# A change to a kernel

A Trainium2 kernel in Tile. Each change is traced through the code before it is run; then its result is given, and at the end why.

## The inputs

From the reference program:

~~~python
D_MODEL = 1024
BATCH = 1
SEQ = 256
DEPTH = 1
DEC_BATCH = 1
DEC_SEQ = 256
PAST_LEN = 128
N_META = 16
GRID_W = 64
CONV_WIDTH = 512
CONV_GROUPS = 8
CONV_KERNEL = 3
N_HEADS = 8
N_KV_HEADS = 2
Q_PER_KV = N_HEADS // N_KV_HEADS
HEAD_DIM = 64
AXIS_DIM = HEAD_DIM // 2
ROPE_THETA = 10000.0
Q_BLOCK = 128
ATTN_WIDTH = N_HEADS * HEAD_DIM
KV_WIDTH = N_KV_HEADS * HEAD_DIM
MIX_WIDTH = CONV_WIDTH + ATTN_WIDTH
IN_WIDTH = 3 * CONV_WIDTH + ATTN_WIDTH + 2 * KV_WIDTH
IN_SPLITS = [CONV_WIDTH, 2 * CONV_WIDTH, 3 * CONV_WIDTH,
             3 * CONV_WIDTH + ATTN_WIDTH, 3 * CONV_WIDTH + ATTN_WIDTH + KV_WIDTH]
PEER_HEADS = 8
PEER_NKEYS = 128
PEER_EXPERTS = PEER_NKEYS * PEER_NKEYS
PEER_QDIM = 256
PEER_HALF = PEER_QDIM // 2
PEER_TOPK = 16
PEER_CHUNK = 256
EPS = 1e-6
kernel_name = 'hymba_conv_gqa_peer_encoder'
_drawn_inputs = setup_inputs
def setup_inputs(seed: int = 0) -> dict:
    key = jax.random.key(seed)
    ks = jax.random.split(key, 16)
    nrm = jax.random.normal
    f32 = jnp.float32
    return {
        'x_prompt': nrm(ks[0], (BATCH, SEQ, D_MODEL), f32),
        'x_sample': nrm(ks[1], (DEC_BATCH, DEC_SEQ, D_MODEL), f32),
        'meta_tokens': nrm(ks[2], (N_META, D_MODEL), f32),
        'norm_mix_g': 1.0 + 0.05 * nrm(ks[3], (DEPTH, D_MODEL), f32),
        'w_in': nrm(ks[4], (DEPTH, D_MODEL, IN_WIDTH), f32) * D_MODEL ** -0.5,
        'conv_w': nrm(ks[5], (DEPTH, CONV_KERNEL, CONV_WIDTH), f32) * CONV_KERNEL ** -0.5,
        'q_norm_g': 1.0 + 0.05 * nrm(ks[6], (DEPTH, HEAD_DIM), f32),
        'k_norm_g': 1.0 + 0.05 * nrm(ks[7], (DEPTH, HEAD_DIM), f32),
        'conv_out_g': 1.0 + 0.05 * nrm(ks[8], (DEPTH, CONV_WIDTH), f32),
        'attn_out_g': 1.0 + 0.05 * nrm(ks[9], (DEPTH, ATTN_WIDTH), f32),
        'w_out': nrm(ks[10], (DEPTH, MIX_WIDTH, D_MODEL), f32) * MIX_WIDTH ** -0.5,
        'norm_ffn_g': 1.0 + 0.05 * nrm(ks[11], (DEPTH, D_MODEL), f32),
        'peer_wq': nrm(ks[12], (DEPTH, D_MODEL, PEER_HEADS * PEER_QDIM), f32) * D_MODEL ** -0.5,
        'peer_subkeys': nrm(ks[13], (DEPTH, PEER_HEADS, 2, PEER_NKEYS, PEER_HALF), f32) * PEER_HALF ** -0.5,
        'peer_u': nrm(ks[14], (DEPTH, PEER_EXPERTS, D_MODEL), f32) * D_MODEL ** -0.5,
        'peer_v': nrm(ks[15], (DEPTH, PEER_EXPERTS, D_MODEL), f32) * 0.25,
    }
def setup_inputs(seed=0):
    import zlib
    import numpy as np
    out = dict(_drawn_inputs(seed))
    spreads = {}
    factors = {}
    for name, (base, spread) in spreads.items():
        noise = np.random.default_rng([zlib.crc32(name.encode()), seed]).standard_normal(out[name].shape)
        drawn = base * np.exp(spread * noise) if base else spread * noise
        out[name] = __import__('jax').numpy.asarray(drawn.astype(out[name].dtype))
    for name, factor in factors.items():
        out[name] = (out[name] * factor).astype(out[name].dtype)
    return out
~~~

## The kernel

This version passes the check below. Parts that the changes do not touch are left out, as marked.

~~~python
from contextlib import ExitStack
import concourse.bass as bass
import concourse.tile as tile
from concourse import mybir
from concourse.masks import make_identity
from concourse._compat import with_exitstack
F32 = mybir.dt.float32
F32R = mybir.dt.float32r
F16 = mybir.dt.float16
U32 = mybir.dt.uint32
AF = mybir.ActivationFunctionType
ALU = mybir.AluOpType
AX = mybir.AxisListType
PSUM = bass.MemoryType.PSUM
DRAM = bass.MemoryType.DRAM
P = 128
D = 1024
NC = 8
NT = 4
SEQ = 256
NM = 16
LK = NM + SEQ
EPS = 1e-6
NEG = -3.0e38
KTOP = 16
PH = 8
STARTS = [0, 16, 24, 29, 33, 36, 38, 40, 42, 43, 44, 45, 46, 47, 48, 49]
NCAND = 50
TD = 384
GSH = float(2 ** 14)
ST = 64
NST = TD // ST
JG = 8
OC = 8
RA = 56
RPH = 3
RPD = 3
HB = {"u": 2, "v": 3}
RB = {"u": 2, "v": 3}
GP2 = 0
GBUF = 5
GEND = 2
GLA = 2
WF = 3.0
@with_exitstack
def encoder_layer(ctx: ExitStack, tc: tile.TileContext, xp, xs_, meta, vec, w_in, w_out, wq,
                  skT, qkg, gffn, rope, iota16, dec, u_t, u_n, v_n, yp, ys, tap=None):
    nc = tc.nc
    act = nc.scalar
    dve = nc.vector
    pool = nc.gpsimd
    pe = nc.tensor
    if tap is None:
        tap = lambda *a: None
    def sb(name, bufs, side="left"):
        return tc.tile_pool(name=name, bufs=bufs, side=side, reuse_waits="tile")
    def ps(name, bufs):
        return tc.tile_pool(name=name, bufs=bufs, space=PSUM, reuse_waits="tile")
    cst = ctx.enter_context(sb("cst", 1))
    drm = ctx.enter_context(tc.tile_pool(name="drm", bufs=1, space=DRAM))
    h = cst.tile([P, NT, D], F32, name="h")
    def load_x(t):
        nc.sync.dma_start(h[:, t, :], (xp, xs_)[t // 2][(t % 2) * P:(t % 2 + 1) * P, :])
    load_x(0)
    ident = cst.tile([P, P], F32, name="ident")
    make_identity(nc, ident)
    ident16 = cst.tile([P, P], F16, name="ident16")
    dve.tensor_copy(ident16, ident)
    vecs = cst.tile([P, 36], F32, name="vecs")
    gmix = vecs[:, 0:8]
# ... lines 71 to 74 left out
    xg = cst.tile([P, D], F32, name="xg")
    mhalf = cst.tile([P, 16], F32, name="mhalf")
    pool.memset(mhalf, -0.5)
    NTD = TD // P
    T0 = NT - NTD
    def rms_scale(stats, src, col, tmp):
        act.activation(tmp, src, AF.Square, accum_out=stats[:, col:col + 1])
    def rsqrt(out, stats, n, scale):
        dve.tensor_scalar(stats, stats, scale, EPS, op0=ALU.mult, op1=ALU.add)
        pool.tensor_tensor(out, stats, mhalf[:stats.shape[0], :n], op=ALU.pow)
    def split_ps(hi, lo, psrc, g):
        act.activation(hi, psrc, AF.Copy, scale=g)
        dve.scalar_tensor_tensor(lo, psrc, g, hi.bitcast(F32), op0=ALU.mult, op1=ALU.subtract)
    with ExitStack() as p1:
        wp = p1.enter_context(sb("wp", 2))
        cat = p1.enter_context(sb("cat", 1))
        catT = [cat.tile([P, NC, 512], F32R, name=f"catT{i}") for i in range(2)]
# ... lines 92 to 97 left out
        def weights(src, s, eng, pool_=None):
            raw = wp.tile([P, NC, 256], F32, tag="wraw", name="wraw")
            eng.dma_start(raw, src[:, s])
            hi = wp.tile([P, NC, 256], F32R, tag="whi", name="whi")
            lo = wp.tile([P, NC, 256], F32R, tag="wlo", name="wlo")
            act.activation(hi, raw, AF.Copy)
            dve.tensor_tensor(lo, raw, hi.bitcast(F32), op=ALU.subtract)
            return hi, lo
        p1x = ExitStack()
        xtp = p1x.enter_context(sb("xtp", 1))
        xT = [xtp.tile([P, NC, 2, LK], F32R, name=f"xT{i}") for i in range(2)]
# ... lines 109 to 111 left out
        mt = tmp.tile([P, D], F32, tag="pr", name="mt", bufs=1)[:NM]
# ... lines 113 to 115 left out
        qg = one.tile([P, 4, 64], F32, name="qg")
        nc.sync.dma_start(qg, bass.AP(tensor=qkg.tensor, offset=qkg.offset, ap=[[0, P], [64, 4], [1, 64]]))
        rp = tmp.tile([P, 2, 2, 64], F32, tag="yn", name="rp")
        nc.sync.dma_start(rp, rope)
        def norm_x(t, ss):
            stat = tmp.tile([P, 1], F32, tag="stat", name="stat")
            rsqrt(stat, ss, 1, 1.0 / D)
            x = tmp.tile([P, D], F32, tag="xs", name="xs")
            dve.tensor_scalar(x, h[:, t, :], stat, None, op0=ALU.mult)
            return x
        def norm_T(dst, x, g):
            for c4 in range(2):
                pt = pst.tile([P, 4, P], F32, tag="tr", name="pt")
                for cc in range(4):
                    c = 4 * c4 + cc
                    pe.transpose(pt[:, cc, :], x[:, c * P:(c + 1) * P], ident)
                for cc in range(4):
                    c = 4 * c4 + cc
                    split_ps(dst(0, c), dst(1, c), pt[:, cc], g[:, c:c + 1])
        ss1 = tmp.tile([P, NT], F32, tag="ss1", name="ss1")
        for t in range(NT):
            sq = tmp.tile([P, D], F32, tag="sq", name="sq", bufs=1)
            rms_scale(ss1, h[:, t, :], t, sq)
            norm_T(lambda i, c: xT[i][:, c, t // 2, NM + (t % 2) * P:NM + (t % 2 + 1) * P], norm_x(t, ss1[:, t:t + 1]), gmix)
            if t == 1:
                mstat = one.tile([NM, 2], F32, name="mstat")
                sq = tmp.tile([P, D], F32, tag="sq", name="sq", bufs=1)
# ... lines 143 to 145 left out
                pm = pst.tile([P, NC, NM], F32, tag="tr", name="pm")
                for c in range(NC):
                    pe.transpose(pm[:, c, :], mt[:, c * P:(c + 1) * P], ident[:NM, :NM])
                mg = tmp.tile([P, NC, NM], F32, tag="kd", name="mg")
                dve.tensor_tensor(mg, pm, gmix[:, :, None].to_broadcast([P, NC, NM]), op=ALU.mult)
                for s in range(2):
                    act.activation(xT[0][:, :, s, 0:NM], mg, AF.Copy)
                    dve.tensor_tensor(xT[1][:, :, s, 0:NM], mg, xT[0][:, :, s, 0:NM].bitcast(F32), op=ALU.subtract)
        tap("xT0", xT[0].bitcast(F32))
        tap("xT1", xT[1].bitcast(F32))
        rt = one.tile([P, 2, 4, 64], F32, name="rt")
# ... lines 157 to 159 left out
        qT = one.tile([P, 4, 512], F32, tag="qT", name="qT")
        kT = one.tile([P, 2, 2, LK], F32, name="kT")
        v_sb = one.tile([P, NT, P], F32, name="v_sb")
        vm = one.tile([NM, P], F32, name="vm")
        vblk = one.tile([P, 8, 64], F32, name="vblk")
        pool.memset(vblk, 0.0)
        def mm3(out, st_, mv, lo_first=False):
            n = 0
            for c in range(NC):
                for a, b in ((0, 0), (0, 1), (1, 0)):
                    pe.matmul(out, st_(a, c), mv(b, c), start=(n == 0), stop=(n == 3 * NC - 1))
                    n += 1
        def normrope(pq, nh, qt, kind, name):
            n = nh * 64
            view = pq.rearrange("p (h d) -> p h d", d=64)
            sq = tmp.tile([P, D], F32, tag="sq", name="sq", bufs=1)
            act.activation(sq[:, :n], pq, AF.Square)
            stat = tmp.tile([P, 8], F32, tag="qst", name="qst")
            dve.tensor_reduce(stat[:, :nh], sq[:, :n].rearrange("p (h d) -> p h d", d=64), axis=AX.X, op=ALU.add)
            rsqrt(stat[:, 4:4 + nh], stat[:, :nh], nh, 1.0 / 64)
            a = tmp.tile([P, nh, 64], F32, tag="ra", name="ra")
            b = tmp.tile([P, nh, 64], F32, tag="rb", name="rb")
            dve.tensor_tensor(a, view, rt[:, qt:qt + 1, kind, :].to_broadcast([P, nh, 64]), op=ALU.mult)
            v5 = pq.rearrange("p (h a f d) -> p h a f d", a=2, f=2, d=16)
            b5 = b.rearrange("p h (a f d) -> p h a f d", a=2, f=2)
            s5 = rt[:, qt:qt + 1, kind + 1, :].rearrange("p o (a f d) -> p o a f d", a=2, f=2)
# ... lines 186 to 189 left out
            dve.tensor_tensor(a, a, stat[:, 4:4 + nh, None].to_broadcast([P, nh, 64]), op=ALU.mult)
            return a
        def k_T(a, rows, dst):
            pk = pst.tile([P, 2, P], F32, tag="tr", name="pk")
            for kv in range(2):
                kd = tmp.tile([P, 2, 64], F32, tag="kd", name="kd")
                dve.tensor_copy(kd[:rows], a[:rows, kv:kv + 1, :].to_broadcast([rows, 2, 64]))
                pe.transpose(pk[:, kv, :rows], kd[:rows].rearrange("p a d -> p (a d)"), ident[:rows, :rows])
            for d_ in dst:
                act.activation(d_, pk[:, :, :rows], AF.Copy)
        w2 = w_kv
        for t in (0, 1, -1, 2, 3):
            pk = psm.tile([P, 256], F32, tag="mm", name="pkv")
            if t < 0:
                mm3(pk, lambda a, c: xT[a][:, c, 0, 0:P], lambda b, c: w2[b][:, c, :])
                sq = tmp.tile([P, D], F32, tag="sq", name="sq", bufs=1)
                act.activation(sq[:NM, :P], pk[:NM, :P], AF.Square)
                stat = tmp.tile([P, 8], F32, tag="qst", name="qst")
                dve.tensor_reduce(stat[:NM, :2], sq[:NM, :P].rearrange("p (h d) -> p h d", d=64), axis=AX.X, op=ALU.add)
                rsqrt(stat[:NM, 4:6], stat[:NM, :2], 2, 1.0 / 64)
                a = tmp.tile([P, 4, 64], F32, tag="ra", name="ra")
# ... lines 211 to 213 left out
                k_T(a, NM, [kT[:, :, 0, 0:NM], kT[:, :, 1, 0:NM]])
                act.activation(vm, pk[:NM, P:256], AF.Copy)
                for hd in range(8):
                    nc.sync.dma_start(vblk[hd * NM:(hd + 1) * NM, hd, :], vm[:, (hd // 4) * 64:(hd // 4) * 64 + 64])
            else:
                s, qt = t // 2, t % 2
                mm3(pk, lambda a, c: xT[a][:, c, s, NM + qt * P:NM + (qt + 1) * P], lambda b, c: w2[b][:, c, :])
                a = normrope(pk[:, :P], 2, qt, 2, "k")
                k_T(a, P, [kT[:, :, s, NM + qt * P:NM + (qt + 1) * P]])
                act.activation(v_sb[:, t, :], pk[:, P:256], AF.Copy)
        for sl in range(2):
            hi, lo = weights(w_in, 1 + sl, nc.sync)
            w2 = (hi, lo)
            for t in range(NT):
                s, qt = t // 2, t % 2
                pq = psm.tile([P, 256], F32, tag="mm", name="pq")
                mm3(pq, lambda a, c: xT[a][:, c, s, NM + qt * P:NM + (qt + 1) * P], lambda b, c: w2[b][:, c, :])
                a = normrope(pq, 4, qt, 0, "q")
                pt = pst.tile([P, 2, P], F32, tag="tr", name="ptq")
                av = a.rearrange("p h d -> p (h d)")
                for i in range(2):
                    pe.transpose(pt[:, i, :], av[:, i * P:(i + 1) * P], ident)
                act.activation(qT[:, 2 * sl:2 * sl + 2, t * P:(t + 1) * P], pt, AF.Copy, scale=0.125)
        tap("qT", qT)
        tap("kT", kT)
        tap("vblk", vblk)
        def attention(t):
            s = t // 2
            pr = tmp.tile([P, 8, LK], F32, tag="pr", name="pr", bufs=1)
            sm = tmp.tile([P, 4, 8], F32, tag="sm", name="sm")
            pv = psv.tile([P, 8, 64], F32, tag="pv", name="pv")
            for hd in range(8):
                o = (hd % 2) * 64
                psc = pss.tile([P, LK], F32, tag="sc", name="psc")
                pe.matmul(psc, qT[o:o + 64, hd // 2, t * P:(t + 1) * P], kT[o:o + 64, hd // 4, s, :], start=True, stop=True)
                dve.tensor_reduce(sm[:, 1, hd:hd + 1], psc, axis=AX.X, op=ALU.max, negate=True)
                act.activation(pr[:, hd, :], psc, AF.Exp, bias=sm[:, 1, hd:hd + 1],
                               accum_out=sm[:, 2, hd:hd + 1])
            pmt = pst.tile([P, P], F32, tag="tr", name="pmt")
            prm = tmp.tile([P, 8, NM], F32, tag="prm", name="prm")
            dve.tensor_copy(prm, pr[:, :, 0:NM])
            pe.transpose(pmt, prm.rearrange("p h m -> p (h m)"), ident)
            pms = tmp.tile([P, P], F32, tag="pms", name="pms")
            act.activation(pms, pmt, AF.Copy)
            pe.matmul(pv.rearrange("p h d -> p (h d)"), pms, vblk.rearrange("p h d -> p (h d)"),
                      start=True, stop=False, skip_group_check=True)
            for h2 in range(4):
                pt = pst.tile([P, 2, 2, P], F32, tag="tr", name="ptp")
                for a in range(2):
                    for b in range(2):
                        pe.transpose(pt[:, a, b, :], pr[:, 2 * h2 + a, NM + b * P:NM + (b + 1) * P], ident)
                pT = tmp.tile([P, 2, 2, P], F32, tag="pT", name="pT")
                act.activation(pT, pt, AF.Copy)
                for b in range(2):
                    for a in range(2):
                        hd = 2 * h2 + a
                        kv = hd // 4
                        pe.matmul(pv[:, hd, :], pT[:, a, b, :], v_sb[:, 2 * s + b, kv * 64:(kv + 1) * 64],
                                  start=False, stop=(b == 1), skip_group_check=True)
            return pv, sm
        def attention_out(t, pv, sm):
            sq = tmp.tile([P, D], F32, tag="sq", name="sq", bufs=1)
            act.activation(sq[:, :512], pv, AF.Square)
            st2 = tmp.tile([P, 4, 8], F32, tag="st2", name="st2")
            dve.tensor_reduce(st2[:, 0], sq[:, :512].rearrange("p (h d) -> p h d", d=64), axis=AX.X, op=ALU.add)
            dve.reciprocal(st2[:, 1], sm[:, 2])
            dve.tensor_tensor(st2[:, 0], st2[:, 0], st2[:, 1], op=ALU.mult)
            dve.tensor_tensor(st2[:, 0], st2[:, 0], st2[:, 1], op=ALU.mult)
            rsqrt(st2[:, 2], st2[:, 0], 8, 1.0 / 64)
            dve.tensor_tensor(st2[:, 3], st2[:, 2], st2[:, 1], op=ALU.mult)
            yn = tmp.tile([P, 8, 64], F32, tag="yn", name="yn")
            dve.tensor_tensor(yn, pv, st2[:, 3, :, None].to_broadcast([P, 8, 64]), op=ALU.mult)
            pt = pst.tile([P, 4, P], F32, tag="tr", name="pty")
            ynf = yn.rearrange("p h d -> p (h d)")
            for i in range(4):
                pe.transpose(pt[:, i, :], ynf[:, i * P:(i + 1) * P], ident)
            for i in range(4):
                split_ps(catT[0][:, 4 + i, t * P:(t + 1) * P], catT[1][:, 4 + i, t * P:(t + 1) * P], pt[:, i, :], ag[:, i:i + 1])
        ones_b = one.tile([P, 2], F32, name="ones_b")
# ... lines 293 to 295 left out
        ycv = one.tile([P, 4, 512], F32, name="ycv")
        cst_ps = []
        wsl = {}
        def conv_w(n):
            sl = n // 2
            if sl not in wsl:
                wsl[sl] = weights(w_in, 3 + sl, nc.sync)
            return wsl[sl], (n % 2) * P
        def conv_chunk(i):
            cb = []
            for which in range(3):
                w2, o = conv_w(3 * i + which)
                for s in range(2):
                    n = 258 if which < 2 else 256
                    pc = psm.tile([P, 258], F32, tag="mm", name="pc")
                    mm3(pc[:, :n], lambda a, c: w2[a][:, c, o:o + P], lambda b, c: xT[b][:, c, s, LK - n:LK])
                    if which == 0:
                        cs = tmp.tile([P, 258], F32, tag="cs", name="cs")
                        act.activation(cs, pc, AF.Copy)
                        cb.append(cs)
                    elif which == 1:
                        u = tmp.tile([P, 258], F32, tag="u", name="u")
                        dve.tensor_tensor(u[:, 0:257], pc[:, 1:258], cb[s][:, 1:258], op=ALU.mult)
                        pool.memset(u[:, 257:258], 0.0)
                        y = tmp.tile([P, 256], F32, tag="cy", name="cy")
                        act.activation(y, u[:, 1:257], AF.Copy, scale=cw[:, i, 1:2])
                        dve.scalar_tensor_tensor(y, u[:, 0:256], cw[:, i, 0:1], y, op0=ALU.mult, op1=ALU.add)
                        dve.scalar_tensor_tensor(y, u[:, 2:258], cw[:, i, 2:3], y, op0=ALU.mult, op1=ALU.add)
                        cb[s] = y
                    else:
                        dve.tensor_tensor(ycv[:, i, s * SEQ:(s + 1) * SEQ], pc[:, :256], cb[s], op=ALU.mult)
        sel = one.tile([2, 2, 64], F32, name="sel")
        dve.tensor_copy(sel, ident[0:2, 0:2, None].to_broadcast([2, 2, 64]))
        def conv_norm(i):
            sq = tmp.tile([P, D], F32, tag="sq", name="sq", bufs=1)
            act.activation(sq[:, :512], ycv[:, i, :], AF.Square)
            pc = pst.tile([P, NT, 2], F32, tag="tr", name="pcs")
            for t in range(NT):
                pe.matmul(pc[:, t, :], sq[:, t * P:(t + 1) * P], ones_b, start=True, stop=True)
            cstat = tmp.tile([P, 2, NT, 2], F32, tag="cstat", name="cstat")
            dve.tensor_scalar(cstat[:, 0], pc, 1.0 / 64, EPS, op0=ALU.mult, op1=ALU.add)
            pool.tensor_tensor(cstat[:, 1], cstat[:, 0], mhalf[:, 0:8].rearrange("p (t a) -> p t a", a=2), op=ALU.pow)
            pcr = pst.tile([2, NT, P], F32, tag="tr", name="pcr")
            for t in range(NT):
                pe.transpose(pcr[:, t, :], cstat[:, 1, t, :], ident)
            crT = tmp.tile([2, 512], F32, tag="crT", name="crT", bufs=1)
            act.activation(crT, pcr.rearrange("p t q -> p (t q)"), AF.Copy)
            pb = pst.tile([P, 512], F32, tag="tr", name="pb")
            pe.matmul(pb, sel.rearrange("p a d -> p (a d)"), crT, start=True, stop=True)
            yn = tmp.tile([P, 512], F32, tag="yn", name="cyn")
            dve.scalar_tensor_tensor(yn, pb, cg[:, i:i + 1], ycv[:, i, :], op0=ALU.mult, op1=ALU.mult)
            act.activation(catT[0][:, i, :], yn, AF.Copy)
            dve.tensor_tensor(catT[1][:, i, :], yn, catT[0][:, i, :].bitcast(F32), op=ALU.subtract)
        for i in range(4):
            o = attention(i)
            if i:
                conv_norm(i - 1)
            conv_chunk(i)
            attention_out(i, *o)
        conv_norm(3)
        tap("catT0", catT[0].bitcast(F32))
        tap("catT1", catT[1].bitcast(F32))
        p1x.close()
        ss2 = one.tile([P, NT, 4], F32, name="ss2")
        for sl in range(4):
            w2 = weights(w_out, sl, nc.sync)
            for t in range(NT):
                po = psm.tile([P, 256], F32, tag="mm", name="po")
                mm3(po, lambda a, c: catT[a][:, c, t * P:(t + 1) * P], lambda b, c: w2[b][:, c, :])
                hs = h[:, t, sl * 256:(sl + 1) * 256]
                dve.tensor_tensor(hs, po, hs, op=ALU.add)
                sq = tmp.tile([P, D], F32, tag="sq", name="sq", bufs=1)
                act.activation(sq[:, :256], hs, AF.Square, accum_out=ss2[:, t, sl:sl + 1])
        tap("h", h)
        gf = one.tile([P, D], F32, tag="qT", name="gf")
# ... lines 371 to 374 left out
        xn0 = [xz.tile([P, NC, P], F32R, name=f"xz{i}") for i in range(2)]
        xf = [xnp.tile([P, NC, TD], F32R, name=f"xn{i}") for i in range(2)]
        for t in range(NT):
            sst = tmp.tile([P, 2], F32, tag="sst", name="sst")
            dve.tensor_reduce(sst[:, 0:1], ss2[:, t], axis=AX.X, op=ALU.add)
            rsqrt(sst[:, 1:2], sst[:, 0:1], 1, 1.0 / D)
            x = xg if t < T0 else tmp.tile([P, D], F32, tag="xs", name="xs")
            dve.scalar_tensor_tensor(x, h[:, t, :], sst[:, 1:2], gf, op0=ALU.mult, op1=ALU.mult)
            for c4 in range(2):
                pt = pst.tile([P, 4, P], F32, tag="tr", name="pt")
                for cc in range(4):
                    c = 4 * c4 + cc
                    pe.transpose(pt[:, cc, :], x[:, c * P:(c + 1) * P], ident)
                sl = slice(4 * c4, 4 * c4 + 4)
                o = (t - T0) * P
                hi, lo = (xn0[i][:, sl, :] if t < T0 else xf[i][:, sl, o:o + P] for i in range(2))
                act.activation(hi, pt, AF.Copy)
                dve.tensor_tensor(lo, pt, hi.bitcast(F32), op=ALU.subtract)
    selp = ctx.enter_context(sb("sel", 1))
    gate_all = selp.tile([P, NT, P], F32, name="gate_all")
    idx_i = selp.tile([P, NT, P], F16, name="idx_i")
    idx_j = selp.tile([P, NT, P], F16, name="idx_j")
    eidx = selp.tile([P, P], U32, name="eidx")
    pS = ctx.enter_context(ps("pS", 2))
    upool = ctx.enter_context(sb("upool", 2))
    apool = ctx.enter_context(sb("apool", 3))
    gdram = drm.tile([NST, P, P, ST], F32, name="gdram")
    rdram = drm.tile([P, RA, TD], F32, name="rdram")
    pe_mark = [None]
    def table(pool_, raw, j, kind, src):
        if j // 2 not in raw:
            r = pool_.tile([P, 2, D], F32, tag=kind + "raw", name=kind + "raw", bufs=RB[kind])
            nc.sync.dma_start(r, src[:, (j // 2) * 2:(j // 2) * 2 + 2])
            raw[j // 2] = r
        r = raw[j // 2][:, j % 2, :]
        hi = pool_.tile([P, D], F32R, tag=kind + "hi", name=kind + "hi", bufs=HB[kind])
        lo = pool_.tile([P, D], F32R, tag=kind + "lo", name=kind + "lo", bufs=HB[kind])
        act.activation(hi, r, AF.Copy)
        dve.tensor_tensor(lo, r, hi.bitcast(F32), op=ALU.subtract)
        return hi, lo
    uraw = {}
    def s_block(j):
        w2 = table(upool, uraw, j, "u", u_t)
        p = pS.tile([P, TD], F32, tag="S", name="pSj")
        n = 0
        for c in range(NC):
            for a, b in ((0, 0), (0, 1), (1, 0)):
                i = pe.matmul(p, w2[a][:, c * P:(c + 1) * P], xf[b][:, c, :], start=(n == 0), stop=(n == 3 * NC - 1))
                n += 1
        pe_mark[0] = i
        gl = apool.tile([P, TD], F32, tag="gl", name="gl")
        act.activation(gl, p, AF.Gelu)
        return gl
    ra_next = [0]
    def ra_block():
        j = ra_next[0]
        ra_next[0] += 1
        gl = s_block(j)
        act.dma_start(rdram[:, j, :], gl)
    GB = 16
    g_state = dict(u=0, v=0)
    pending = []
    def gather_issue():
        u, v = g_state["u"], g_state["v"]
        if u < P and u < v + 2 * GB:
            kind, k = "u", u
        elif v < P:
            kind, k = "v", v
        else:
            return
        g_state[kind] += 1
        r = ga.tile([P, D], F32, tag="g", name="grow")
        i = pool.indirect_dma_start(out=r, out_offset=None, in_=(u_n if kind == "u" else v_n),
                                    in_offset=bass.IndirectOffsetOnAxis(ap=eidx[:, k:k + 1], axis=0))
        if pe_mark[0] is not None:
            tc.add_manual_dep(i.ins, pe_mark[0].ins.name,
                              mybir.DependencyInfo(mybir.DependencyClass.Sync, mybir.DependencyReason.DATA),
                              reason="pace")
        pending.append((kind, k, r))
    def gather_use(n, after=None):
        for _ in range(min(n, len(pending))):
            kind, k, r = pending.pop(0)
            if kind == "u":
                i = dve.scalar_tensor_tensor(r, r, 1.0, xg, op0=ALU.mult, op1=ALU.mult, accum_out=dots[:, k:k + 1])
            else:
                i = dve.scalar_tensor_tensor(h[:, 0, :], r, aw[:, k:k + 1], h[:, 0, :], op0=ALU.mult, op1=ALU.add)
            if after is not None:
                tc.add_manual_dep(i.ins, after.ins.name,
                                  mybir.DependencyInfo(mybir.DependencyClass.NoSync, mybir.DependencyReason.DATA),
                                  reason="order")
            if kind == "u" and k % GB == GB - 1:
                sl = slice(k - GB + 1, k + 1)
                act.activation(aw[:, sl], dots[:, sl], AF.Gelu)
                dve.tensor_tensor(aw[:, sl], aw[:, sl], gate_all[:, 0, sl], op=ALU.mult)
    with ExitStack() as p2:
        psq = p2.enter_context(ps("psq", 2))
        psn = p2.enter_context(ps("psn", 2))
        psg = p2.enter_context(ps("psg", 2))
        with ExitStack() as p2a:
            tk = p2a.enter_context(sb("tk", 1))
            t2 = p2a.enter_context(sb("t2", 2))
            sk = tk.tile([P, 16, P], F32, name="sk")
            act.dma_start(sk, skT)
            dc = tk.tile([P, 3, 16, 16], F16, name="dc")
            act.dma_start(dc, dec)
            sv = tk.tile([P, NT, 16, KTOP], F32, name="sv")
            si = tk.tile([P, NT, 16, KTOP], U32, name="si")
            cv = tk.tile([P, NT, PH, KTOP], F32, name="cv")
            cp = tk.tile([P, NT, PH, KTOP], U32, name="cp")
            gs = tk.tile([P, NT, PH], F32, name="gs")
            scores = [tk.tile([P, NTD, P], F32, name=f"sc{i}") for i in range(16)]
            def top16(vals, idxs, src, n, tag):
                dve.max(vals[:, 0:8], src)
                dve.max_index(idxs[:, 0:8], vals[:, 0:8], src)
                s2 = t2.tile([P, n], F32, tag=tag, name=tag)
                dve.match_replace(s2, vals[:, 0:8], src, NEG)
                dve.max(vals[:, 8:16], s2)
                dve.max_index(idxs[:, 8:16], vals[:, 8:16], s2)
            def keys_top(hd, t):
                for hp in (2 * hd, 2 * hd + 1):
                    top16(sv[:, t, hp], si[:, t, hp], scores[hp][:, t - T0, :], P, "s2")
            def pairs_top(hd, ta, tb):
                n_t = tb - ta
                cd = t2.tile([P, NT, NCAND], F32, tag="cd", name="cd")[:, :n_t]
                s0 = sv[:, ta:tb, 2 * hd, :]
                s1 = sv[:, ta:tb, 2 * hd + 1, :]
                for a in range(5):
                    n = 16 // (a + 1)
                    o = STARTS[a]
                    dve.tensor_tensor(cd[:, :, o:o + n], s0[:, :, a:a + 1].to_broadcast([P, n_t, n]), s1[:, :, 0:n], op=ALU.add)
                dve.tensor_tensor(cd[:, :, 36:42].rearrange("p t (a b) -> p t a b", b=2),
                                  s0[:, :, 5:8, None].to_broadcast([P, n_t, 3, 2]),
                                  s1[:, :, None, 0:2].to_broadcast([P, n_t, 3, 2]), op=ALU.add)
                dve.tensor_tensor(cd[:, :, 42:50], s0[:, :, 8:16], s1[:, :, 0:1].to_broadcast([P, n_t, 8]), op=ALU.add)
                for t in range(ta, tb):
                    top16(cv[:, t, hd], cp[:, t, hd], cd[:, t - ta], NCAND, "c2")
            def gates(t):
                ge_ = gate_all[:, t].rearrange("p (h k) -> p h k", k=KTOP)
                dve.tensor_tensor(ge_, cv[:, t], cv[:, t, :, 0:1].to_broadcast([P, PH, KTOP]), op=ALU.subtract)
                act.activation(gate_all[:, t], gate_all[:, t], AF.Exp)
                dve.tensor_reduce(gs[:, t], ge_, axis=AX.X, op=ALU.add)
                dve.reciprocal(gs[:, t], gs[:, t])
                dve.tensor_tensor(ge_, ge_, gs[:, t, :, None].to_broadcast([P, PH, KTOP]), op=ALU.mult)
            def lookup(mask, tab2, out):
                w = t2.tile([P, PH, 16, 16], F16, tag="lk", name="lk", bufs=1)
                if tab2 is None:
                    dve.tensor_tensor(w.rearrange("p h a k -> p h (a k)"), mask.rearrange("p h a k -> p h (a k)"),
                                      dc[:, 1:2].rearrange("p o a k -> p o (a k)").to_broadcast([P, PH, 256]), op=ALU.mult)
                else:
                    dve.tensor_tensor(w.rearrange("p h a (k r) -> p (h a) k r", r=2),
                                      mask.rearrange("p h a (k r) -> p (h a) k r", r=2),
                                      tab2.rearrange("p h a r -> p (h a) r")[:, :, None, :].to_broadcast([P, PH * 16, 8, 2]),
                                      op=ALU.mult)
                n = 8
                while n > 1:
                    dve.tensor_tensor(w[:, :, 0:n, :], w[:, :, 0:n, :], w[:, :, n:2 * n, :], op=ALU.add)
                    n //= 2
                dve.tensor_tensor(out, w[:, :, 0, :], w[:, :, 1, :], op=ALU.add)
            def decode(t):
                s16 = t2.tile([P, 16, KTOP], F16, tag="s16", name="s16", bufs=1)
                dve.tensor_copy(s16, si[:, t])
                c16 = t2.tile([P, PH, KTOP], F16, tag="c16", name="c16", bufs=1)
                dve.tensor_copy(c16, cp[:, t])
                s4 = s16.rearrange("p (h q) k -> p h q k", q=2)
                di = t2.tile([P, PH, KTOP, 2], F16, tag="di", name="di", bufs=1)
                dj = t2.tile([P, PH, KTOP, 2], F16, tag="dj", name="dj", bufs=1)
# ... lines 541 to 544 left out
                mk = t2.tile([P, PH, 16, 16], F16, tag="mk", name="mk", bufs=1)
# ... lines 546 to 548 left out
                b16 = t2.tile([P, PH, KTOP], F16, tag="b16", name="b16", bufs=1)
                lookup(mk, None, b16)
                dve.tensor_tensor(b16, c16, b16, op=ALU.subtract)
                mk2 = t2.tile([P, PH, 16, 16], F16, tag="mk", name="mk2", bufs=1)
                dve.tensor_tensor(mk2, b16[:, :, None, :].to_broadcast([P, PH, 16, 16]),
                                  dc[:, 2:3].to_broadcast([P, PH, 16, 16]), op=ALU.is_equal)
                lookup(mk2, dj, idx_j[:, t].rearrange("p (h k) -> p h k", k=KTOP))
                if t < T0:
                    dve.scalar_tensor_tensor(eidx, idx_i[:, t], 128.0, idx_j[:, t], op0=ALU.mult, op1=ALU.add)
            with sb("wp2", 2) as wp:
                for hd in range(PH):
                    raw = wp.tile([P, NC, 256], F32, tag="wraw", name="qraw")
                    nc.sync.dma_start(raw, wq[:, hd])
                    hi = wp.tile([P, NC, 256], F32R, tag="whi", name="qhi")
                    lo = wp.tile([P, NC, 256], F32R, tag="wlo", name="qlo")
                    act.activation(hi, raw, AF.Copy)
                    dve.tensor_tensor(lo, raw, hi.bitcast(F32), op=ALU.subtract)
                    w2 = (hi, lo)
                    p0 = psg.tile([P, 256], F32, tag="g", name="p0")
                    n = 0
                    for c in range(NC):
                        for a, b in ((0, 0), (0, 1), (1, 0)):
                            pe.matmul(p0, xn0[a][:, c, :], w2[b][:, c, :], start=(n == 0), stop=(n == 3 * NC - 1))
                            n += 1
                    q0 = t2.tile([P, 256], F32, tag="q0", name="q0", bufs=1)
                    act.activation(q0, p0, AF.Copy)
                    p0t = psg.tile([P, 2, P], F32, tag="g", name="p0t")
                    for pp in range(2):
                        pe.transpose(p0t[:, pp, :], q0[:, pp * P:(pp + 1) * P], ident)
                    q0t = t2.tile([P, 2, P], F32, tag="q0t", name="q0t", bufs=1)
                    act.activation(q0t, p0t, AF.Copy)
                    p0s = psg.tile([P, 2, P], F32, tag="g", name="p0s")
                    for pp in range(2):
                        pe.matmul(p0s[:, pp, :], q0t[:, pp, :], sk[:, 2 * hd + pp, :], start=True, stop=True)
                    for pp in range(2):
                        top16(sv[:, 0, 2 * hd + pp], si[:, 0, 2 * hd + pp], p0s[:, pp, :], P, "s2")
                    pairs_top(hd, 0, T0)
                    for pp in range(2):
                        hp = 2 * hd + pp
                        pq = psq.tile([P, TD], F32, tag="q", name="pqq")
                        n = 0
                        for c in range(NC):
                            for a, b in ((0, 0), (0, 1), (1, 0)):
                                pe.matmul(pq, w2[a][:, c, pp * P:(pp + 1) * P], xf[b][:, c, :], start=(n == 0), stop=(n == 3 * NC - 1))
                                n += 1
                        qs = t2.tile([P, TD], F32, tag="qs", name="qs")
                        act.activation(qs, pq, AF.Copy)
                        pn = psn.tile([P, NTD, P], F32, tag="n", name="pn")
                        for t in range(NTD):
                            pe.matmul(pn[:, t, :], qs[:, t * P:(t + 1) * P], sk[:, hp, :], start=True, stop=True)
                        act.activation(scores[hp], pn, AF.Copy)
                ra_block()
                ra_block()
            xzp.__exit__(None, None, None)
            ga = ctx.enter_context(sb("ga", GBUF, "right"))
            dots = ga.tile([P, P], F32, name="dots", bufs=1)
            aw = ga.tile([P, P], F32, name="aw", bufs=1)
            for hd in range(PH):
                for t in range(T0, NT):
                    keys_top(hd, t)
                pairs_top(hd, T0, NT)
                for q in range(RPH):
                    ra_block()
                    if GP2 and q % GP2 == 0:
                        gather_use(1)
                        gather_issue()
            for t in range(T0, NT):
                gates(t)
            for t in (1, 2, 3, 0):
                if t < T0:
                    gates(t)
                decode(t)
# ... lines 621 to 628 left out
        io = og.tile([P, P], F16, name="io")
        act.dma_start(io, iota16)
        iv = io.rearrange("p (a r) -> p a r", r=2)
        v4 = lambda x: x.rearrange("p t (a r) -> p t a r", r=2)
        ra0 = ra_next[0]
        for s in range(NST):
            t = T0 + (s * ST) // P
            if (s * ST) % P == 0:
                pi = psn.tile([P, 2, P], F16, tag="n", name="pi")
                pe.transpose(pi[:, 0, :], idx_i[:, t], ident16)
                pe.transpose(pi[:, 1, :], idx_j[:, t], ident16)
                pg = psq.tile([P, P], F32, tag="q", name="pg")
                pe.transpose(pg, gate_all[:, t], ident)
                glf = og.tile([P, P], F32, tag="glf", name="glf", bufs=2)
                dup = og.tile([P, 4, P, 2], F16, tag="dup", name="dup", bufs=2)
# ... lines 644 to 648 left out
            gst = oh.tile([P, P, ST], F32, tag="gst", name="gst")
            for o in range(ST // OC):
                t0 = (s * ST) % P + o * OC
                oi = oh.tile([P, OC, P], F16, tag="oi", name="oi")
                oj = oh.tile([P, OC, P], F16, tag="oj", name="oj")
                gh = oh.tile([P, OC, P], F16, tag="gh", name="gh")
                gl = oh.tile([P, OC, P], F16, tag="gl16", name="gl16")
                sl4 = lambda k: dup[:, k, t0:t0 + OC, None, :].to_broadcast([P, OC, 64, 2])
                ib = iv[:, None, :, :].to_broadcast([P, OC, 64, 2])
                dve.tensor_tensor(v4(oi), sl4(0), ib, op=ALU.is_equal)
                dve.tensor_tensor(v4(oj), sl4(1), ib, op=ALU.is_equal)
                dve.tensor_tensor(v4(gh), v4(oj), sl4(2), op=ALU.mult)
                if (o % 4) < GLA:
                    for q in range(OC):
                        act.activation(gl[:, q, :], oj[:, q, :], AF.Copy, scale=glf[:, t0 + q:t0 + q + 1])
                else:
                    dve.tensor_tensor(v4(gl), v4(oj), sl4(3), op=ALU.mult)
                for q in range(OC // 4):
                    pg = psg.tile([P, 4, P], F32, tag="g", name="pgm")
                    for r in range(4):
                        k = 4 * q + r
                        pe.matmul(pg[:, r, :], oi[:, k, :], gh[:, k, :], start=True, stop=False)
                        pe.matmul(pg[:, r, :], oi[:, k, :], gl[:, k, :], start=False, stop=True)
                    tt = o * OC + 4 * q
                    act.activation(gst[:, :, tt:tt + 4].rearrange("p j t -> p t j"), pg, AF.Copy, scale=1.0 / GSH)
                want = ra0 + (RA - ra0) * (s * (ST // OC) + o + 1) // (NST * (ST // OC))
                while ra_next[0] < want:
                    ra_block()
                    if GP2 and ra_next[0] % GP2 == 0:
                        gather_use(1)
                        gather_issue()
            nc.sync.dma_start(gdram[s], gst)
    vp = ctx.enter_context(sb("vp", 2))
    gp = ctx.enter_context(sb("gp", 2))
    pacc = ctx.enter_context(ps("pacc", 1))
    acc = [[pacc.tile([P, 512], F32, name=f"acc{t}_{q}") for q in range(2)] for t in range(NTD)]
    vraw = {}
    vn3 = v_n.rearrange("(i j) d -> i j d", j=P)
    nra = RA // JG
    fresh = list(range(nra, P // JG))
    ra_g = list(range(nra))
    gorder = []
    while fresh or ra_g:
        k = -(-len(fresh) // (len(ra_g) + 1))
        for _ in range(k):
            gorder.append(fresh.pop(0))
        if ra_g:
            gorder.append(ra_g.pop(0))
    order = [g * JG + jj for g in gorder for jj in range(JG)]
    gls = {}
# ... lines 699 to 701 left out
    def prep(n):
        while ahead[0] < min(n, P):
            j = order[ahead[0]]
            ahead[0] += 1
            if j < RA:
                if j % 4 == 0:
                    r = gp.tile([P, 4, TD], F32, tag="rin", name="rin")
                    nc.sync.dma_start(r, rdram[:, j:j + 4, :])
                    rin[j // 4] = r
                gls[j] = rin[j // 4][:, j % 4, :]
            else:
                gls[j] = s_block(j)
# ... lines 714 to 716 left out
    total = 2 * P - g_state["u"] - g_state["v"]
    weight = [1.0 if j < RA else WF for j in order]
    wsum = sum(weight[:P - GEND])
    for step in range(P):
        j = order[step]
        g = j // JG
        if step % JG == 0:
            gt = gp.tile([P, NST, JG, ST], F32, tag="gt", name="gt")
# ... lines 725 to 728 left out
        v2 = table(vp, vraw, j, "v", vn3)
        gl = gls.pop(j)
        a = vp.tile([P, TD], F32, tag="a", name="a", bufs=2)
        dve.tensor_tensor(a.rearrange("p (s t) -> p s t", t=ST), gl.rearrange("p (s t) -> p s t", t=ST), gt[:, :, j % JG, :], op=ALU.mult)
        ah = vp.tile([P, TD], F32R, tag="ah", name="ah", bufs=3)
        al = vp.tile([P, TD], F32R, tag="al", name="al", bufs=3)
        act.activation(ah, a, AF.Copy)
        last_dve = dve.tensor_tensor(al, a, ah.bitcast(F32), op=ALU.subtract)
        first, last = step == 0, step == P - 1
        for t in range(NTD):
            for n, (x, y) in enumerate(((ah, 0), (ah, 1), (al, 0))):
                for q in range(2):
                    i = pe.matmul(acc[t][q], x[:, t * P:(t + 1) * P], v2[y][:, q * 512:(q + 1) * 512],
                                  start=first and n == 0, stop=last and n == 2, skip_group_check=True)
        pe_mark[0] = i
# ... lines 744 to 751 left out
        for _ in range(n):
# ... lines 753 to 766 left out
    def vecT(a):
        return a.reshape(-1, P).T
# ... lines 769 to 774 left out
    def wl(a):
        return c(a.reshape(NC, P, -1, 256).transpose(1, 2, 0, 3))
# ... lines 777 to 803 left out
def kernel(**inputs):
# ... lines 805 to 809 left out
    for name, a in layout(**inputs).items():
        a = np.ascontiguousarray(a)
        arrays["in_" + name] = a
        args[name] = nc.dram_tensor("in_" + name, a.shape, mybir.dt.from_np(a.dtype), kind="ExternalInput").ap()
    for name in ("yp", "ys"):
        args[name] = nc.dram_tensor("out_" + name, (SEQ, D), F32, kind="ExternalOutput").ap()
# ... lines 816 to 820 left out
~~~

## The check

Each version is built for the chip and then run in the instruction-level simulator with its race detector on. The run must end, and the outputs must be finite and agree with the reference within bounds. A version can fail by a data race, a semaphore race, a deadlock, NaN or inf, wrong values, a read of memory that it has not written, or a refusal by the build. The simulator fills memory that was never written with NaN and refuses most reads of bytes that still belong to an earlier tile. Tile gives a tile its slot at its first write; tiles of one tag take their slots in the order in which the code first writes them, while other ready work may be reordered; a deadlock over slots is found when the kernel is built.

## Change 1, to the kernel above

~~~diff
--- before.py
+++ after.py
@@ -32,7 +32,7 @@
 NST = TD // ST
 JG = 8
 OC = 8
-RA = 56
+RA = 64
 RPH = 3
 RPD = 3
 HB = {"u": 2, "v": 3}
@@ -40,7 +40,7 @@
 GP2 = 0
 GBUF = 5
 GEND = 2
-GLA = 2
+GLA = 1
 WF = 3.0
 @with_exitstack
 def encoder_layer(ctx: ExitStack, tc: tile.TileContext, xp, xs_, meta, vec, w_in, w_out, wq,
@@ -281,6 +281,8 @@
             dve.tensor_tensor(st2[:, 0], st2[:, 0], st2[:, 1], op=ALU.mult)
             rsqrt(st2[:, 2], st2[:, 0], 8, 1.0 / 64)
             dve.tensor_tensor(st2[:, 3], st2[:, 2], st2[:, 1], op=ALU.mult)
+            return pv, st2
+        def attention_fin(t, pv, st2):
             yn = tmp.tile([P, 8, 64], F32, tag="yn", name="yn")
             dve.tensor_tensor(yn, pv, st2[:, 3, :, None].to_broadcast([P, 8, 64]), op=ALU.mult)
             pt = pst.tile([P, 4, P], F32, tag="tr", name="pty")
@@ -335,6 +337,8 @@
             cstat = tmp.tile([P, 2, NT, 2], F32, tag="cstat", name="cstat")
             dve.tensor_scalar(cstat[:, 0], pc, 1.0 / 64, EPS, op0=ALU.mult, op1=ALU.add)
             pool.tensor_tensor(cstat[:, 1], cstat[:, 0], mhalf[:, 0:8].rearrange("p (t a) -> p t a", a=2), op=ALU.pow)
+            return cstat
+        def conv_fin(i, cstat):
             pcr = pst.tile([2, NT, P], F32, tag="tr", name="pcr")
             for t in range(NT):
                 pe.transpose(pcr[:, t, :], cstat[:, 1, t, :], ident)
@@ -346,13 +350,16 @@
             dve.scalar_tensor_tensor(yn, pb, cg[:, i:i + 1], ycv[:, i, :], op0=ALU.mult, op1=ALU.mult)
             act.activation(catT[0][:, i, :], yn, AF.Copy)
             dve.tensor_tensor(catT[1][:, i, :], yn, catT[0][:, i, :].bitcast(F32), op=ALU.subtract)
+        cs_ = ys_ = None
         for i in range(4):
             o = attention(i)
             if i:
-                conv_norm(i - 1)
+                conv_fin(i - 1, cs_)
+            ys_ = attention_out(i, *o)
             conv_chunk(i)
-            attention_out(i, *o)
-        conv_norm(3)
+            attention_fin(i, *ys_)
+            cs_ = conv_norm(i)
+        conv_fin(3, cs_)
         tap("catT0", catT[0].bitcast(F32))
         tap("catT1", catT[1].bitcast(F32))
         p1x.close()
@@ -555,6 +562,39 @@
                 lookup(mk2, dj, idx_j[:, t].rearrange("p (h k) -> p h k", k=KTOP))
                 if t < T0:
                     dve.scalar_tensor_tensor(eidx, idx_i[:, t], 128.0, idx_j[:, t], op0=ALU.mult, op1=ALU.add)
+            later = []
+            def late(n):
+                for _ in range(min(n, len(later))):
+                    later.pop(0)()
+            def q_proj(hp, w2, pp):
+                pq = psq.tile([P, TD], F32, tag="q", name="pqq")
+                n = 0
+                for c in range(NC):
+                    for a, b in ((0, 0), (0, 1), (1, 0)):
+                        pe.matmul(pq, w2[a][:, c, pp * P:(pp + 1) * P], xf[b][:, c, :], start=(n == 0), stop=(n == 3 * NC - 1))
+                        n += 1
+                qs = t2.tile([P, TD], F32, tag="qs", name="qs")
+                act.activation(qs, pq, AF.Copy)
+                later.append(lambda: key_scores(hp, qs))
+            def key_scores(hp, qs):
+                pn = psn.tile([P, NTD, P], F32, tag="n", name="pn")
+                for t in range(NTD):
+                    pe.matmul(pn[:, t, :], qs[:, t * P:(t + 1) * P], sk[:, hp, :], start=True, stop=True)
+                act.activation(scores[hp], pn, AF.Copy)
+            def tile0_T(q0, hd):
+                p0t = psg.tile([P, 2, P], F32, tag="g", name="p0t")
+                for pp in range(2):
+                    pe.transpose(p0t[:, pp, :], q0[:, pp * P:(pp + 1) * P], ident)
+                q0t = t2.tile([P, 2, P], F32, tag="q0t", name="q0t", bufs=1)
+                act.activation(q0t, p0t, AF.Copy)
+                later.append(lambda: tile0_scores(q0t, hd))
+            def tile0_scores(q0t, hd):
+                p0s = psg.tile([P, 2, P], F32, tag="g", name="p0s")
+                for pp in range(2):
+                    pe.matmul(p0s[:, pp, :], q0t[:, pp, :], sk[:, 2 * hd + pp, :], start=True, stop=True)
+                for pp in range(2):
+                    top16(sv[:, 0, 2 * hd + pp], si[:, 0, 2 * hd + pp], p0s[:, pp, :], P, "s2")
+                pairs_top(hd, 0, T0)
             with sb("wp2", 2) as wp:
                 for hd in range(PH):
                     raw = wp.tile([P, NC, 256], F32, tag="wraw", name="qraw")
@@ -572,31 +612,12 @@
                             n += 1
                     q0 = t2.tile([P, 256], F32, tag="q0", name="q0", bufs=1)
                     act.activation(q0, p0, AF.Copy)
-                    p0t = psg.tile([P, 2, P], F32, tag="g", name="p0t")
-                    for pp in range(2):
-                        pe.transpose(p0t[:, pp, :], q0[:, pp * P:(pp + 1) * P], ident)
-                    q0t = t2.tile([P, 2, P], F32, tag="q0t", name="q0t", bufs=1)
-                    act.activation(q0t, p0t, AF.Copy)
-                    p0s = psg.tile([P, 2, P], F32, tag="g", name="p0s")
-                    for pp in range(2):
-                        pe.matmul(p0s[:, pp, :], q0t[:, pp, :], sk[:, 2 * hd + pp, :], start=True, stop=True)
-                    for pp in range(2):
-                        top16(sv[:, 0, 2 * hd + pp], si[:, 0, 2 * hd + pp], p0s[:, pp, :], P, "s2")
-                    pairs_top(hd, 0, T0)
-                    for pp in range(2):
-                        hp = 2 * hd + pp
-                        pq = psq.tile([P, TD], F32, tag="q", name="pqq")
-                        n = 0
-                        for c in range(NC):
-                            for a, b in ((0, 0), (0, 1), (1, 0)):
-                                pe.matmul(pq, w2[a][:, c, pp * P:(pp + 1) * P], xf[b][:, c, :], start=(n == 0), stop=(n == 3 * NC - 1))
-                                n += 1
-                        qs = t2.tile([P, TD], F32, tag="qs", name="qs")
-                        act.activation(qs, pq, AF.Copy)
-                        pn = psn.tile([P, NTD, P], F32, tag="n", name="pn")
-                        for t in range(NTD):
-                            pe.matmul(pn[:, t, :], qs[:, t * P:(t + 1) * P], sk[:, hp, :], start=True, stop=True)
-                        act.activation(scores[hp], pn, AF.Copy)
+                    late(2)
+                    q_proj(2 * hd, w2, 0)
+                    later.append(lambda q0=q0, hd=hd: tile0_T(q0, hd))
+                    late(1)
+                    q_proj(2 * hd + 1, w2, 1)
+                late(9)
                 ra_block()
                 ra_block()
             xzp.__exit__(None, None, None)
@@ -609,9 +630,6 @@
                 pairs_top(hd, T0, NT)
                 for q in range(RPH):
                     ra_block()
-                    if GP2 and q % GP2 == 0:
-                        gather_use(1)
-                        gather_issue()
             for t in range(T0, NT):
                 gates(t)
             for t in (1, 2, 3, 0):
~~~

### Trace

1. The diff, in order.
 - Constants: `RA` 56 to 64 (shape of `rdram`, `nra`, `want`, `j < RA`); `GLA` 2 to 1 (which engine makes `gl`).
 - `attention_out` is split. The first half returns `pv, st2`; `attention_fin` does `yn`, `pty` and the `catT` writes.
 - `conv_norm` is split. The first half returns `cstat`; `conv_fin` does `pcr`, `crT`, `pb`, `cyn`.
 - The four-trip loop is reordered around these halves.
 - New closures `q_proj`, `key_scores`, `tile0_T`, `tile0_scores` and a FIFO `later`, drained by `late(n)`. Tags: `q` (psq, 2), `n` (psn, 2), `g` (psg, 2), `q0` (bufs 1), `q0t` (bufs 1), `qs` (t2, 2).
 - The head loop now calls `late(2)`, `q_proj`, an append, `late(1)`, `q_proj`; `late(9)` follows the loop.
 - A `GP2` block is removed from the `RPH` loop.

2. `RA = 64`. `rdram` grows in DRAM to [128, 64, 384]. `ra_block` runs 2 times after the heads and 8*3 = 24 times in the key loop, so `ra0 = 26` if no left-out line adds one. In the gate loop the last `want` is 26 + 38*48/48 = 64, so every row 0..63 is written. `nra = 64 // 8 = 8` and `fresh` holds groups 8..15. The read `rdram[:, j:j + 4, :]` ends at row 63. Indices close.

3. `GLA = 1`. For `o % 4 == 0` the `gl` rows come from `act.activation`; for 1, 2, 3 they come from `dve.tensor_tensor(v4(gl), v4(oj), sl4(3), ...)`. The second branch already ran for `o % 4` of 2 and 3, so `dup[:, 3]` is a source already in use. All `OC` rows are written either way.

4. Does `attention_fin` read anything not yet written? `st2[:, 3]` is written by the last line before `return pv, st2`, and `pv` by `attention(i)`. Between them stands only `conv_chunk(i)`, which uses psm tag `mm`, tags `cs`, `u`, `cy` and, through `conv_w`, the `wp` tags `wraw`, `whi`, `wlo`; none is `pv` or `st2`. The next `attention` comes after `attention_fin`. That closes.

5. `conv_norm(i)` now follows `conv_chunk(i)`, which writes `ycv[:, i, ...]` for both `s`. `conv_fin(i - 1, cs_)` reads the `cstat` of the prior trip; only one such tile is pending at a time. Trip 0 skips it by `if i:`, and `conv_fin(3, cs_)` ends the series. `cyn` and `yn` share a tag, but each is used up inside its own function. Closed.

6. The removed `GP2` block was guarded by `GP2 = 0`, so it emitted nothing.

7. Now `later`. Write K for `key_scores(hp)`, T for `tile0_T(hd)`, S for `tile0_scores(hd)`. Each head adds K, T, K directly, and T adds an S: four entries per head, while `late(2)` and `late(1)` pop three. So the queue should fall behind. By hand:
 - hd 0: `late(2)` pops none; K0, T0 are added; `late(1)` runs K0; left [T0, K1].
 - hd 1: runs T0 (adds S0) and K1; then S0; left [K2, T1, K3].
 - hd 2: runs K2, T1 (adds S1); then K3; left [S1, K4, T2, K5].
 - hd 3: runs S1, K4; then T2 (adds S2); left [K5, K6, T3, S2, K7].
 - hd 4: runs K5, K6; then T3 (adds S3); left [S2, K7, K8, T4, S3, K9].
 - hd 5: begins with its own `p0` and `q0`, then `late(2)` runs S2, K7.

8. Does the lag hurt the one-slot tiles? `q0` has `bufs=1`, and from hd 1 on `act.activation(q0, p0, AF.Copy)` of head k precedes `tile0_T` of head k-1 in the code. The new `q0` must wait until the transposes of the old one have finished. Those are on another engine and need only the old `q0` and a `g` slot, so the scheduler can place them first. At hd 1, `p0_0` is already freed by `q0_0`, `p0_1` holds one slot, and `p0t_0` takes the other. This alone is satisfiable.

9. `q0t` also has `bufs=1`. T3 is emitted at hd 4, S2 at hd 5, so `q0t_3` has to wait for the matmuls of S2, which read `q0t_2` and write `p0s_2` in tag `g`. Does `g`, with two slots, always leave room? The first writes of the tag, in code order:
 `p0_0`; `p0_1`, `p0t_0`, `p0s_0`; `p0_2`, `p0t_1`; `p0_3`, `p0s_1`, `p0t_2`; `p0_4`, `p0t_3`; `p0_5`, `p0s_2`, ...

10. Walk from `p0_3`. It holds slot A; its release is `q0_3`, which waits for T2. `p0s_1` takes B after `p0t_1` is copied out, and is freed by `top16`. `p0t_2` takes B; T2 frees `q0_2`, so `q0_3` runs and frees A. S1 has read `q0t_1`, so `q0t_2` is written and frees B. Up to here all moves.

11. `p0_4` takes one slot, say A, and `p0t_3` takes B. The T3 transposes read `q0_3` and release it, so `q0_4` runs and frees A. `p0_5` is next in the tag and takes A. The state is now A = `p0_5`, B = `p0t_3`, and the next first write is `p0s_2`.
 - B is freed by `act.activation(q0t, p0t, AF.Copy)` of head 3. It needs the single `q0t` slot, held by `q0t_2`, whose last readers are the S2 matmuls into `p0s_2`. So B waits for `p0s_2`.
 - A is freed by `q0_5`. It needs the single `q0` slot, held by `q0_4`, whose readers are the T4 transposes into `p0t_4`. T4 comes after S2 in the queue, and `p0t_4` needs a `g` slot itself. So A waits for `p0t_4`.
 Neither slot can be released, and `p0s_2` waits on both.

12. Could reordering escape this? Giving `p0s_2` a slot before `p0_5` would break the order of first writes within the tag. Letting `p0t_4` go first would break it too, and both slots are full anyway. `psg` is built with `ps("psg", 2)` and no other pool backs the tag. The cycle does not depend on timing.

13. `qs` for completeness: `qs_7` is written with K5 still queued, so it waits for K5, which needs only an `n` slot. That is satisfiable, but it does not open the cycle above. The lambdas take `hp`, `qs`, `q0t`, `hd` from the arguments and locals of the function call that made them and `q0`, `hd` by defaults, so no closure picks up a later tile. Values would have been right had the schedule existed.

14. Weighing: constants, attention and convolution splits close. The fault is the lagging queue, with `q0` and `q0t` at one buffer and three tile kinds in the two `g` slots. It is met on every schedule, while the kernel is being built, before any simulated value exists. The forecast is a slot deadlock around heads 4 and 5.

Verdict before the run: it deadlocks (chance of passing: 4 in 100).

### Result

The version deadlocked.

~~~text
DeadlockException: Deadlock detected!
Tile q0t_3285 (needed by I-3286, InstActivation from kernel.py::589) is waiting for a slot of tag 'q0t' (without tag= or offset=, a tile's tag is its name) of pool 't2' (bufs=1); all of that tag's slots are held by q0t_3183.
Tile p0s_3347 (needed by I-3348, InstMatmult from kernel.py::594) is waiting for a slot of tag 'g' of pool 'psg' (bufs=2); all of that tag's slots are held by p0_3320, p0t_3282.
Tile q0_3345 (needed by I-3346, InstActivation from kernel.py::614) is waiting for a slot of tag 'q0' (without tag= or offset=, a tile's tag is its name) of pool 't2' (bufs=1); all of that tag's slots are held by q0_3243.
Tile gl_8219 (needed by I-8220, InstActivation from kernel.py::433) is waiting for a slot of tag 'gl' (without tag= or offset=, a tile's tag is its name) of pool 'apool' (bufs=3); all of that tag's slots are held by gl_8082, gl_8113, gl_8146.
Tile pSj_8345 (needed by I-8346, InstMatmult from kernel.py::429) is waiting for a slot of tag 'S' of pool 'pS' (bufs=2); all of that tag's slots are held by pSj_8194, pSj_8269.
Tile uhi_8493 (needed by I-8495, InstActivation from kernel.py::419) is waiting for a slot of tag 'uhi' (without tag= or offset=, a tile's tag is its name) of pool 'upool' (bufs=2); all of that tag's slots are held by uhi_8341, uhi_8417.
Tile uraw_9003 (needed by I-9004, InstDMACopy from kernel.py::414) is waiting for a slot of tag 'uraw' (without tag= or offset=, a tile's tag is its name) of pool 'upool' (bufs=2); all of that tag's slots are held by uraw_8415, uraw_8868.
If the tiles on a line above must be live at the same time, raise bufs= for their tag or give some of them another tag.
  line 834, in kernel: with tile.TileContext(nc) as tc:
~~~

## Trying a fix

Step 11 already found this cycle: `p0_3320` and `p0t_3282`, the holders of tag `g`, are its `p0_5` and `p0t_3`; waiting `p0s_3347` is `p0s_2`; `q0t_3183` and `q0_3243` are `q0t_2` and `q0_4`. The `apool`, `pS` and `upool` lines stand behind it.

~~~diff
--- before.py
+++ after.py
@@ -613,7 +613,7 @@
                     q0 = t2.tile([P, 256], F32, tag="q0", name="q0", bufs=1)
                     act.activation(q0, p0, AF.Copy)
-                    late(2)
+                    late(3)
+                    later.append(lambda q0=q0, hd=hd: tile0_T(q0, hd))
                     q_proj(2 * hd, w2, 0)
-                    later.append(lambda q0=q0, hd=hd: tile0_T(q0, hd))
                     late(1)
                     q_proj(2 * hd + 1, w2, 1)
~~~

Each head now queues T, K; `late(1)` runs T, leaving K, S, K, which the next `late(3)` empties. So `tile0_T` precedes the next `q0`, and `tile0_scores` the next `q0t`. Two `qs` slots suffice. The final `late(9)` holds no T, so the scores that its precomputed `min` would have left unrun (heads 6 and 7) all run. No tile is added; later phases under `RA = 64`, not yet simulated, are the main remaining risk. Chance of passing: 87 in 100.

The patched version passed the check.

The run confirms that the build finds an order and that the values agree; the patched version was not run on a chip. It cures the fault and keeps the deferral, giving up only the lag that let entries wait over further heads. `late` still fixes `min(n, len(later))` before entries append others, which is harmless only while its last drain holds no `tile0_T`. The `apool`, `pS` and `upool` lines went away with those pools untouched, so they hold no cycle of their own.

## Why change 1 failed

The rule that decides is the check's: tiles of one tag are first written in code order, within the `bufs` set in the code. Before the change, each head ran `p0`, `p0t`, `p0s` inline, so every reader of `q0` and `q0t` stood before the next write of that tile.

On a chip. The build stops while the instructions are being ordered, so no program exists and nothing reaches a chip.

The trace in hindsight. Step 7 decided it, by counting four entries against three pops and running the queue; step 11 turned that into the cycle. Step 13 is false where it says that values would have been right had the schedule existed. Run on by hand, the queue holds [S4, K12, T6, K13, S5, K14, T7, K15] after hd 7; `late(9)` fixes its count at these eight, so the S6 and S7 that T6 and T7 append never run, and tile 0 would lack its scores for heads 6 and 7. In the patched version only K14, S7 and K15 remain there, and all run. Step 2's `ra0 = 26` depends on left-out lines, as it said. The result settles step 12: the order of first writes left no escape. It does not by itself test steps 3 to 5; the patched version, which keeps those edits, passed.

To carry over. When inline work is moved into a deferred FIFO, count entries added (those added by entries included) against entries popped per trip, and check that the last drain also runs what its entries append. Whether or not the queue lags, list the first writes of each shared tag and check them, with the readers that free each slot, against `bufs`.
